# A change to a kernel

A Trainium2 kernel in raw Bass. Each change is traced through the code before it is run; then its result is given, and at the end why.

## The inputs

From the reference program:

~~~python
D_MODEL = 1024
BATCH = 1
SEQ = 1024
DEPTH = 2
CTX_LEN = 256
GRID_W = 64
NA_HEADS = 4
NA_HEAD_DIM = 64
NA_WIN_R = 8
NA_WIN_C = 16
WA_HEADS = 4
WA_KV_HEADS = 2
WA_HEAD_DIM = 64
WA_WINDOW = 128
WA_BLOCK = 128
GLA_HEADS = 4
GLA_DK = 64
GLA_DV = 128
GLA_GATE_RANK = 16
GLA_GATE_TAU = 16.0
GLA_CHUNK = 64
NA_WIDTH = NA_HEADS * NA_HEAD_DIM
WA_Q_WIDTH = WA_HEADS * WA_HEAD_DIM
WA_KV_WIDTH = WA_KV_HEADS * WA_HEAD_DIM
GLA_QK_WIDTH = GLA_HEADS * GLA_DK
GLA_V_WIDTH = GLA_HEADS * GLA_DV
MIX_WIDTH = NA_WIDTH + WA_Q_WIDTH + GLA_V_WIDTH
IN_WIDTH = 3 * NA_WIDTH + WA_Q_WIDTH + 2 * WA_KV_WIDTH + 2 * GLA_QK_WIDTH + 2 * GLA_V_WIDTH + 2 * GLA_GATE_RANK
FF_DIM = 2816
FF_CONV = 3
ROPE_THETA = 10000.0
EPS = 1e-6
kernel_name = 'hybrid_na_swa_gla_dit_trunk'
_drawn_inputs = setup_inputs
def setup_inputs(seed: int = 0) -> dict:
    key = jax.random.key(seed)
    ks = jax.random.split(key, 20)
    def nrm(k, shape, scale):
        return jax.random.normal(k, shape, jnp.float32) * scale
    return {
        'x': nrm(ks[0], (BATCH, SEQ, D_MODEL), 1.0),
        'c': nrm(ks[1], (BATCH, D_MODEL), 1.0),
        'ctx': nrm(ks[2], (BATCH, CTX_LEN, D_MODEL), 1.0),
        'c_ctx': nrm(ks[3], (D_MODEL,), 1.0),
        'w_mod': nrm(ks[4], (DEPTH, D_MODEL, 6 * D_MODEL), 0.5 * D_MODEL ** -0.5),
        'b_mod': nrm(ks[5], (DEPTH, 6 * D_MODEL), 0.02),
        'norm1_g': 1.0 + nrm(ks[6], (DEPTH, D_MODEL), 0.05),
        'norm2_g': 1.0 + nrm(ks[7], (DEPTH, D_MODEL), 0.05),
        'w_in': nrm(ks[8], (DEPTH, D_MODEL, IN_WIDTH), D_MODEL ** -0.5),
        'na_rpb': nrm(ks[9], (DEPTH, NA_HEADS, 2 * NA_WIN_R - 1, 2 * NA_WIN_C - 1), 0.1),
        'wa_sink': nrm(ks[10], (DEPTH, WA_HEADS), 0.5),
        'gla_gate_w': nrm(ks[11], (DEPTH, 2, GLA_GATE_RANK, GLA_QK_WIDTH), GLA_GATE_RANK ** -0.5),
        'gla_gate_b': nrm(ks[12], (DEPTH, 2, GLA_QK_WIDTH), 0.1),
        'gla_norm_g': 1.0 + nrm(ks[13], (DEPTH, GLA_DV), 0.05),
        'w_out': nrm(ks[14], (DEPTH, MIX_WIDTH, D_MODEL), MIX_WIDTH ** -0.5),
        'ffn_w_up': nrm(ks[15], (DEPTH, D_MODEL, 2 * FF_DIM), D_MODEL ** -0.5),
        'ffn_conv_w': nrm(ks[16], (DEPTH, FF_CONV, FF_DIM), FF_CONV ** -0.5),
        'ffn_conv_b': nrm(ks[17], (DEPTH, FF_DIM), 0.02),
        'ffn_w_down': nrm(ks[18], (DEPTH, FF_DIM, D_MODEL), FF_DIM ** -0.5),
        'final_norm_g': 1.0 + nrm(ks[19], (D_MODEL,), 0.05),
    }
def setup_inputs(seed=0):
    import zlib
    import numpy as np
    out = dict(_drawn_inputs(seed))
    spreads = {}
    factors = {'norm1_g': 2.794,
     'na_rpb': 8.0,
     'wa_sink': 64.0,
     'gla_gate_b': 6.297,
     'gla_norm_g': 5.349,
     'ffn_conv_b': 8.0,
     'norm2_g': 4.789}
    for name, (base, spread) in spreads.items():
        noise = np.random.default_rng([zlib.crc32(name.encode()), seed]).standard_normal(out[name].shape)
        drawn = base * np.exp(spread * noise) if base else spread * noise
        out[name] = jnp.asarray(drawn.astype(out[name].dtype))
    for name, factor in factors.items():
        out[name] = (out[name] * factor).astype(out[name].dtype)
    return out
~~~

## The kernel

This version passes the check below. Parts that the changes do not touch are left out, as marked.

~~~python
from contextlib import ExitStack
import numpy as np
import concourse.bass as bass
from concourse import mybir
F32 = mybir.dt.float32
F32R = mybir.dt.float32r
ALU = mybir.AluOpType
ACT = mybir.ActivationFunctionType
AX = mybir.AxisListType.X
P = 128
D = 1024
KT = D // P
DEPTH = 2
SEQ = 1024
CTX = 256
T = SEQ + CTX
# ... lines 17 to 19 left out
EPS = 1e-6
TAU = 16.0
HEADS = 4
CHUNK = 64
NCH = T // CHUNK
# ... lines 25 to 30 left out
def chunks(n):
    return [(c, min(512, n - c)) for c in range(0, n, 512)]
def segments(n):
    return [(0, SEQ, 0)] + ([(SEQ, CTX, 1)] if n > SEQ else [])
def build(nc, io, out):
    ctx = ExitStack()
    with ctx:
        def sb(name, shape, dt=F32):
            return ctx.enter_context(nc.sbuf_tensor(name, shape, dt))
        def shared(*specs):
            with ExitStack() as s:
                return [s.enter_context(nc.sbuf_tensor(n, shp, dt)) for n, shp, dt in specs]
# ... lines 43 to 46 left out
        def sem(name):
            if name not in sems:
                run = name.split("_")[0]
                if run in RUNS:
                    bank = banks[RUNS.index(run) % 2]
                    used = sum(1 for k in sems if k.split("_")[0] == run)
                    if used == len(bank):
                        bank.append(ctx.enter_context(nc.semaphore(f"bank{RUNS.index(run) % 2}_{used}")))
                    sems[name] = bank[used]
                else:
                    sems[name] = ctx.enter_context(nc.semaphore(name))
            return sems[name]
        proj_fm = nc.dram_tensor("proj_fm", (NFM * P, T), F32, kind="Internal").ap()
        proj_tm = nc.dram_tensor("proj_tm", (NTOK, P, NTM), F32, kind="Internal").ap()
        mix_fm = nc.dram_tensor("mix_fm", (KT, P, T), F32, kind="Internal").ap()
        x = sb("x", [P, KT, T])
        mod = sb("mod", [P, DEPTH * 48, 2])
        bmod = sb("bmod", [P, DEPTH * 48])
        gains = sb("gains", [P, 2 * DEPTH + 1, KT])
        coef = sb("coef", [P, DEPTH * 2, KT, 2])
# ... lines 67 to 72 stand in the diff
        conv_b = sb("conv_b", [P, DEPTH, NFF])
        wm, rows = shared(("wm", [P, 3, KT, 512], F32), ("rows", [2, DEPTH * 48 * P], F32))
        dense = ctx.enter_context(ExitStack())
# ... lines 76 to 83 stand in the diff
            ("w2_raw", [P, KT, HALF], F32), ("w2_hi", [P, KT, HALF], F32R), ("w2_lo", [P, KT, HALF], F32R),
            ("stage2", [P, 2, HALF], F32))
        (fw_raw, fw_hi, fw_lo, hid_hi, hid_lo, G, cv) = shared(
            ("fw_raw", [P, 3, KT * P], F32),
            ("fw_hi", [P, 4, KT * P], F32R), ("fw_lo", [P, 4, KT * P], F32R),
            ("hid_hi", [P, 2, T], F32R), ("hid_lo", [P, 2, T], F32R), ("G", [P, T + 4], F32), ("cv", [P, T + 4], F32))
        dense.close()
        (k_raw, k_sw, k_hi, k_lo, v_att, bias_t, Pm, PT, q_blk, q_swb, qb, mx, nmax, sums, tot, rec, o_att, o_st,
         rope_c, rope_s) = shared(
            ("k_raw", [P, 2, T], F32), ("k_sw", [P, 2, SEQ], F32),
# ... lines 94 to 111 left out
        ps = ctx.enter_context(nc.psum_tensor("ps", [P, 8, 512], F32))
        flat = ps[:, :, :].rearrange("p b n -> p (b n)")
        phase_done = sem("phase_done")
        count = {}
        def end_phase(eng, name, run=None):
# ... lines 117 to 135 left out
        def mod_act(act):
# ... lines 137 to 139 left out
            with act.Fori(0, NU // 3) as i:
                for u in range(3):
                    act.wait_ge(sem("row_done"), i * 3 + u + 4)
                    act.copy(rows[:, bass.ts(i * 3 + u, 512)], ps[0:2, u, :]).then_inc(sem("row_out"), 1)
        def mod_pe(pe):
            pe.sem_inc(sem("row_done"), 3)
            pe.wait_ge(sem("silu_ready"), 1)
            with pe.Fori(0, NU // 3) as i:
                for u in range(3):
                    pe.wait_ge(sem(f"wm_in{u}"), i * 16 + 16)
                    pe.wait_ge(sem("row_out"), i * 3 + u + 1)
                    for k in range(KT):
# ... lines 152 to 158 stand in the diff
        def mod_dve(dve):
            dve.wait_ge(sem("mod_t"), 1)
            dve.tensor_tensor(mod[:], ps[:, 4, 0:DEPTH * 96].rearrange("p (t s) -> p t s", s=2),
                              bmod[:].unsqueeze(2).broadcast_to([P, DEPTH * 48, 2]), ALU.add).then_inc(sem("mod_v"), 1)
            dve.wait_ge(sem("mod_v"), 1)
            for l in range(DEPTH):
                for w in range(2):
                    t0 = l * 48 + (3 * w + 1) * KT
                    dve.scalar_tensor_tensor(coef[:, 2 * l + w], mod[:, t0:t0 + KT, :], 1.0,
                                             gains[:, 2 * l + w, :].unsqueeze(2).broadcast_to([P, KT, 2]),
                                             ALU.add, ALU.mult)
# ... lines 170 to 223 stand in the diff
            act.copy(w_hi[:, u, :], w_raw[:, u, :]).then_inc(sem(s + "w_hi"), 1)
        def tile_split_pool(pool, s, t, u):
            pool.wait_ge(sem(s + "w_hi"), t + 1)
            pool.tensor_tensor(w_lo[:, u, :], w_raw[:, u, :], w_hi[:, u, :], ALU.subtract).then_inc(sem(s + "w_lo"), 1)
        def tile_load(sp, s, t, u, src, raw_free):
            if raw_free is not None:
                sp.wait_ge(sem(s + "w_lo"), raw_free)
            sp.dma_start(w_raw[:, u:u + 1, :], src[bass.ts(t, 1)].rearrange("o p n -> p o n"))\
              .then_inc(sem(f"{s}w_in{u}"), 16)
        def tile_pe(pe, s, t, u, tn):
            pe.wait_ge(sem(s + "w_lo"), t + 1)
            pe.wait_ge(sem(s + "evac"), t + 1)
            wh = w_hi[:, u, :].rearrange("p (k m) -> p k m", m=P)
            wl = w_lo[:, u, :].rearrange("p (k m) -> p k m", m=P)
            cs = chunks(tn)
            for c, n in cs:
                o = flat[:, u * 1536 + c:u * 1536 + c + n]
                for k in range(KT):
                    pe.matmul(o, wh[:, k], h_hi[:, k, c:c + n], start=(k == 0), stop=False)
                    pe.matmul(o, wh[:, k], h_lo[:, k, c:c + n], start=False, stop=False)
                    mm = pe.matmul(o, wl[:, k], h_hi[:, k, c:c + n], start=False, stop=(k == KT - 1))
            mm.then_inc(sem(s + "w_free"), 1)
# ... lines 246 to 280 left out
        def proj_act(act, l):
            s = f"p{l}_"
            for half in range(2):
# ... lines 284 to 286 left out
                act.wait_ge(sem(s + "w2_in"), 16 * (half + 1))
                if half:
                    act.wait_ge(sem(s + "w2_free"), 1)
                act.copy(w2_hi[:], w2_raw[:]).then_inc(sem(s + "w2_hi"), 1)
        def proj_pool(pool, l):
            s = f"p{l}_"
            for half in range(2):
                with pool.Fori(4 * half, 4 * half + 4) as i:
                    for u in range(2):
                        tile_split_pool(pool, s, i * 2 + u, u)
                pool.wait_ge(sem(s + "w2_hi"), half + 1)
                pool.tensor_tensor(w2_lo[:], w2_raw[:], w2_hi[:], ALU.subtract).then_inc(sem(s + "w2_lo"), 1)
        def proj_pe(pe, l):
            s = f"p{l}_"
            pe.sem_inc(sem(s + "w_free"), 2)
            for half in range(2):
                with pe.Fori(4 * half, 4 * half + 4) as i:
                    for u in range(2):
                        tile_pe(pe, s, i * 2 + u, u, T)
                pe.wait_ge(sem(s + "w2_lo"), half + 1)
                for j in range(NTOK):
                    pe.wait_ge(sem(s + "evac2"), half * NTOK + j + 1)
                    tok = slice(j * P, (j + 1) * P)
                    o = ps[:, 6 + j % 2, 0:HALF]
                    for k in range(KT):
                        pe.matmul(o, h_hi[:, k, tok], w2_hi[:, k, :], start=(k == 0), stop=False)
                        pe.matmul(o, h_lo[:, k, tok], w2_hi[:, k, :], start=False, stop=False)
                        mm = pe.matmul(o, h_hi[:, k, tok], w2_lo[:, k, :], start=False, stop=(k == KT - 1))
                    mm.then_inc(sem(s + "done2"), 1)
                pe.wait_ge(sem(s + "done2"), NTOK * (half + 1))
                pe.sem_inc(sem(s + "w2_free"), 1)
        def proj_dve(dve, l):
            s = f"p{l}_"
            dve.sem_inc(sem(s + "evac"), 2)
            dve.sem_inc(sem(s + "evac2"), 2)
            def tile(t, u, first):
                dve.wait_ge(sem(s + "w_free"), t + 3)
                if not first:
                    dve.wait_ge(sem(f"{s}st_out{u}"), 8 * t + (0 if u == 0 else -8))
                dve.tensor_copy(stage[:, u, :], flat[:, u * 1536:u * 1536 + T]).then_inc(sem(s + "staged"), 1)
                dve.wait_ge(sem(s + "staged"), t + 1)
                dve.sem_inc(sem(s + "evac"), 1)
# ... lines 329 to 572 left out
        def att_pe(pe, l, kind):
# ... lines 574 to 601 left out
            def weigh(n, u, h, geom):
# ... lines 603 to 612 left out
                at = 256 * u + h * 64
                ntile = nl // P + 2
                for t in range(ntile):
                    kt = (w0 + t) if t < nl // P else SEQ // P + t - nl // P
                    mm = pe.matmul(ps[:, 6, at:at + 64], PT[:, h % 2, t * P:(t + 1) * P],
# ... lines 618 to 621 left out
            def turn_out(n, u):
# ... lines 623 to 625 left out
                for g in range(2):
                    mm = pe.transpose(ps[:, 7, g * P:(g + 1) * P], o_att[:, u, g * P:(g + 1) * P], ident[:])
                mm.then_inc(sem(s + "o_turned"), 1)
            def body(n, u, here, nxt):
                nl = KW[kind] * P if here[1] else 0
                for h in range(HEADS):
# ... lines 632 to 638 left out
                    elif not (isinstance(n, int) and n == 0):
                        turn_out(n - 1, 1 - u)
                weigh(n, u, HEADS - 1, here)
            for h in range(2):
                scores(0, 0, h, (att_window(kind, 0), True))
# ... lines 644 to 650 stand in the diff
            to = T if l == 0 else SEQ
            sp.dma_start(lr, proj_fm[LR * P:LR * P + 32, :]).then_inc(sem(s + "lr_in"), 16)
            sp.dma_start(gw[:], io["gate_w"][l].rearrange("h r c -> r h c")).then_inc(sem(s + "lr_in"), 16)
            sp.dma_start(gb[:], io["gate_b"][l]).then_inc(sem(s + "lr_in"), 16)
# ... lines 655 to 657 left out
            def head(h):
                u = h % 2
                if h >= 2:
                    sp.wait_ge(sem(s + "qpp"), h - 1)
                    sp.wait_ge(sem(s + "kp"), h - 1)
                for dup in range(2):
                    half = slice(64 * dup, 64 * dup + 64)
# ... lines 665 to 670 left out
                if h >= 2:
                    sp.wait_ge(sem(s + "y"), h - 1)
                    sp.dma_start(mix_fm[4 + h - 2, :, 0:to], oT[:, h - 2, 0:to]).then_inc(sem(s + "y_out"), 16)
                sp.dma_start(gate[:, u, 0:to], proj_fm[(G_OUT + h) * P:(G_OUT + h + 1) * P, 0:to]).then_inc(sem(s + "gate_in"), 16)
# ... lines 675 to 679 left out
            for h in range(HEADS - 2, HEADS):
                sp.wait_ge(sem(s + "y"), h + 1)
                sp.dma_start(mix_fm[4 + h, :, 0:to], oT[:, h, 0:to]).then_inc(sem(s + "y_out"), 16)
            sp.wait_ge(sem(s + "y_out"), 16 * HEADS)
        def gla_act(act, l):
# ... lines 685 to 700 stand in the diff
                if h >= 1:
                    act.wait_ge(sem(s + "kp"), h)
                    act.wait_ge(sem(s + "qp"), h)
                act.activation(ek[:], b[:], ACT.Exp, scale=-1.0 / TAU).then_inc(sem(s + "ek"), 1)
                act.activation(eq[:], b[:], ACT.Exp, scale=1.0 / TAU).then_inc(sem(s + "eq"), 1)
                act.activation(d_ref[:, u], c_ref[:], ACT.Exp, scale=1.0 / TAU)
                act.activation(d_last[:, u], b_last[:], ACT.Exp, scale=1.0 / TAU)
                act.activation(d_lr[:, u], dif[:], ACT.Exp, scale=1.0 / TAU).then_inc(sem(s + "decay"), 1)
            def turned(h):
                for r, n in enumerate(ROUNDS):
                    act.wait_ge(sem(s + "kt"), h * 3 + r + 1)
                    act.copy(kT[:, h % 2, 4 * r:4 * r + n, :], ps[:, 5, 0:n * P].rearrange("p (j c) -> p j c", c=P))\
                       .then_inc(sem(s + "kt_out"), 1)
# ... lines 714 to 742 stand in the diff
            no = to // P
            pe.wait_ge(sem(s + "lr_in"), 48)
            for h in range(HEADS):
                if h >= 2:
                    pe.wait_ge(sem(s + "abs"), h - 1)
                    pe.wait_ge(sem(s + "min"), h - 1)
                at = 1536 * (h % 2)
                for c, n in chunks(T):
                    mm = pe.matmul(flat[:, at + c:at + c + n], gw[:, h, :], lr[:, c:c + n], start=True, stop=True)
                mm.then_inc(sem(s + "logit"), 1)
            def turn(h):
                pe.wait_ge(sem(s + "kp"), h + 1)
                for r, n in enumerate(ROUNDS):
                    if 3 * h + r:
                        pe.wait_ge(sem(s + "kt_out"), h * 3 + r)
                    for j in range(n):
                        t = 4 * r + j
                        mm = pe.transpose(ps[:, 5, j * P:(j + 1) * P], kp[:, h % 2, t * P:(t + 1) * P], ident[:])
                    mm.then_inc(sem(s + "kt"), 1)
            pe.wait_ge(sem(s + "abs"), HEADS)
            pe.wait_ge(sem(s + "min"), HEADS)
            turn(0)
            for h in range(HEADS):
                u = h % 2
                pe.wait_ge(sem(s + "v_in"), 16 * (h + 1))
                pe.wait_ge(sem(s + "qp"), h + 1)
                for r, n in enumerate(ROUNDS):
                    if 3 * h + r:
                        pe.wait_ge(sem(s + "att_out"), h * 3 + r)
                    for j in range(2 * n):
# ... lines 773 to 775 left out
                        mm = pe.matmul(ps[0:CHUNK, 7, j * CHUNK:(j + 1) * CHUNK], kp[64:P, u, cols], qp[64:P, u, cols], start=True, stop=True)
# ... lines 777 to 779 left out
                        pe.wait_ge(sem(s + "u_out"), h * 3 + r)
                    for j in range(n):
                        t = 4 * r + j
                        pe.matmul(ps[:, 3, j * P:(j + 1) * P], kT[0:64, u, t, :], v_g[0:64, u, t, :], start=True, stop=True)
                        mm = pe.matmul(ps[:, 4, j * P:(j + 1) * P], kT[64:P, u, t, :], v_g[64:P, u, t, :], start=True, stop=True)
# ... lines 785 to 790 left out
                    pe.wait_ge(sem(s + "var"), h)
                pe.wait_ge(sem(s + "att_out"), h * 3 + 3)
                pe.wait_ge(sem(s + "state_f"), (h + 1) * (NCH - 1))
                pe.wait_ge(sem(s + "state_b"), (h + 1) * (NCH - 1))
                pe.wait_ge(sem(s + "qpp"), h + 1)
                for t in range(no):
# ... lines 797 to 799 left out
                    for e in range(2):
                        ch = 2 * t + e
                        mm = pe.matmul(flat[:, ch * CHUNK:(ch + 1) * CHUNK], S[:, ch, :],
                                       qpp[:, u, ch * CHUNK:(ch + 1) * CHUNK], start=False, stop=(e == 1))
                mm.then_inc(sem(s + "o"), 1)
            squares(pe, s, HEADS - 1, to)
        def squares(pe, s, h, to):
            pe.wait_ge(sem(s + "o_out"), h + 1)
            pe.wait_ge(sem(s + "sq"), h + 1)
            for c, n in chunks(to):
                mm = pe.matmul(flat[:, c:c + n], ones[:], var[:, c:c + n], start=True, stop=True)
            mm.then_inc(sem(s + "ssq"), 1)
        order_f = list(range(NCH_LAT, NCH)) + list(range(NCH_LAT))
        order_b = list(range(NCH - 1, NCH_LAT - 1, -1)) + list(range(NCH_LAT - 1, -1, -1))
        def gla_states(eng, s, h, half, order, name):
            eng.wait_ge(sem(s + "u_out"), h * 3 + 3)
            eng.wait_ge(sem(s + "decay"), h + 1)
            if h:
                eng.wait_ge(sem(s + "o"), h)
            for m in range(NCH - 1):
                a, c = order[m], order[m + 1]
                if m:
                    eng.wait_ge(sem(s + name), h * (NCH - 1) + m)
                eng.scalar_tensor_tensor(S[half, c, :], S[half, a, :], d_last[half, h % 2, a:a + 1], U[half, a, :],
                                         ALU.mult, ALU.add).then_inc(sem(s + name), 1)
        def gla_pool(pool, l):
            s = f"g{l}_"
            pool.memset(S[0:64, order_f[0], :], 0.0).then_inc(sem(s + "zeroed"), 1)
            pool.wait_ge(sem(s + "zeroed"), 1)
            pool.memset(S[64:P, order_b[0], :], 0.0).then_inc(sem(s + "zeroed"), 1)
            pool.wait_ge(sem(s + "zeroed"), 2)
            pool.memset(att_f[:], 0.0).then_inc(sem(s + "zeroed"), 1)
            pool.memset(att_b[:], 0.0).then_inc(sem(s + "zeroed"), 1)
            def keys(h):
                pool.wait_ge(sem(s + "qk_in"), 64 * (h + 1))
                pool.wait_ge(sem(s + "ek"), h + 1)
                pool.tensor_tensor(kp[:, h % 2], kd[:, h % 2, :], ek[:], ALU.mult).then_inc(sem(s + "kp"), 1)
            def queries(h):
                u = h % 2
                pool.wait_ge(sem(s + "eq"), h + 1)
                pool.tensor_tensor(qp[:, u], qd[:, u, :], eq[:], ALU.mult).then_inc(sem(s + "qp"), 1)
                pool.wait_ge(sem(s + "qp"), h + 1)
# ... lines 842 to 864 stand in the diff
            bc = b[:].rearrange("p (n c) -> p n c", c=CHUNK)
            mid = CHUNK // 2
# ... lines 867 to 871 left out
            def scan(h):
                g = oT[:, h, :]
                dve.wait_ge(sem(s + "sub"), h + 1)
                if h == 0:
                    dve.wait_ge(sem(s + "mask_in"), 48)
                else:
                    dve.wait_ge(sem(s + "decay"), h)
                chain(dve.tensor_tensor_scan(b[0:64, :], smask[0:64, :], g[0:64, :], 0.0, ALU.mult, ALU.add))
                chain(dve.tensor_tensor_scan(b[64:P, ::-1], smask[64:P, ::-1], g[64:P, ::-1], 0.0, ALU.mult, ALU.add))
            def against_middle(h):
                chain(dve.tensor_copy(c_ref[0:64, :], bc[0:64, :, mid - 1]))
                chain(dve.tensor_copy(c_ref[64:P, :], bc[64:P, :, mid]))
                chain(dve.tensor_copy(b_last[0:64, :], bc[0:64, :, CHUNK - 1]))
                chain(dve.tensor_copy(b_last[64:P, :], bc[64:P, :, 0]))
                chain(dve.tensor_tensor(dif[:], b_last[:], c_ref[:], ALU.subtract))
                chain(dve.tensor_tensor(bc, bc, c_ref[:].unsqueeze(2).broadcast_to([P, NCH, CHUNK]), ALU.subtract))
                dve.tensor_scalar(b[:], b[:], -CLAMP, CLAMP, ALU.max, ALU.min).then_inc(sem(s + "x"), 1)
            U2 = U[:].rearrange("p (j e) c -> p j e c", e=2)
            def round_out(h, r, n):
                dve.wait_ge(sem(s + "att"), h * 3 + r + 1)
                for dst, bank, m in ((att_f, 6, mask_f), (att_b, 7, mask_b)):
                    src = ps[0:CHUNK, bank, 0:2 * n * CHUNK].rearrange("p (j e c) -> p j e c", e=2, c=CHUNK)
                    for e in range(2):
                        ins = dve.tensor_tensor(dst[64 * e:64 * e + 64, 4 * r:4 * r + n, 64 * e:64 * e + 64],
                                                src[:, :, e, :], m[:].unsqueeze(1).broadcast_to([CHUNK, n, CHUNK]), ALU.mult)
# ... lines 897 to 899 left out
                for e in range(2):
                    ins = dve.tensor_tensor(U2[:, 4 * r:4 * r + n, e, :],
# ... lines 902 to 938 stand in the diff
        def wo_sp(sp, l):
            s = f"o{l}_"
            tn = wo_tn(l)
            tile_load(sp, s, 0, 0, io["w_out"][l], None)
            tile_load(sp, s, 1, 1, io["w_out"][l], None)
            for k in range(KT):
                if k >= 2:
                    sp.wait_ge(sem(s + "y_lo"), k - 1)
                sp.dma_start(stage[:, k % 2, 0:tn], mix_fm[k, :, 0:tn]).then_inc(sem(f"{s}y_in{k % 2}"), 16)
            with sp.Fori(0, 3) as i:
                for u in range(2):
                    tile_load(sp, s, i * 2 + u + 2, u, io["w_out"][l], i * 2 + u + 1)
        def wo_act(act, l):
            s = f"o{l}_"
            tn = wo_tn(l)
            for t in range(2):
                tile_split_act(act, s, t, t)
            for k in range(KT):
                act.wait_ge(sem(f"{s}y_in{k % 2}"), 16 * (k // 2 + 1))
                act.copy(h_hi[:, k, 0:tn], stage[:, k % 2, 0:tn]).then_inc(sem(s + "y_hi"), 1)
            with act.Fori(1, 4) as i:
                for u in range(2):
                    tile_split_act(act, s, i * 2 + u, u)
        def wo_pool(pool, l):
            s = f"o{l}_"
            tn = wo_tn(l)
            for t in range(2):
                tile_split_pool(pool, s, t, t)
            with pool.Fori(1, 4) as i:
                for u in range(2):
                    tile_split_pool(pool, s, i * 2 + u, u)
        def wo_pe(pe, l):
            s = f"o{l}_"
            pe.sem_inc(sem(s + "w_free"), 2)
            pe.wait_ge(sem(s + "y_lo"), KT)
            with pe.Fori(0, 4) as i:
                for u in range(2):
                    tile_pe(pe, s, i * 2 + u, u, wo_tn(l))
        def wo_dve(dve, l):
            s = f"o{l}_"
            tn = wo_tn(l)
            dve.sem_inc(sem(s + "evac"), 2)
            for k in range(KT):
                dve.wait_ge(sem(s + "y_hi"), k + 1)
                dve.tensor_tensor(h_lo[:, k, 0:tn], stage[:, k % 2, 0:tn], h_hi[:, k, 0:tn], ALU.subtract)\
                   .then_inc(sem(s + "y_lo"), 1)
            with dve.Fori(0, 4) as i:
                for u in range(2):
                    t = i * 2 + u
                    dve.wait_ge(sem(s + "w_free"), t + 3)
                    for c, n, g in segments(tn):
                        xs = x[:, bass.ts(t, 1), c:c + n].rearrange("p o n -> p (o n)")
                        ins = dve.scalar_tensor_tensor(xs, flat[:, u * 1536 + c:u * 1536 + c + n],
                                                       mod[:, bass.ds(t + l * 48 + 2 * KT, 1), g:g + 1].rearrange("p o n -> p (o n)"),
                                                       xs, ALU.mult, ALU.add)
                    ins.then_inc(sem(s + "evac"), 1)
# ... lines 995 to 997 left out
        def ffn_sp(sp, l):
            s = f"u{l}_"
            with sp.Fori(0, NFF) as i:
                for kind in range(3):
                    src = io["w_up"][l] if kind < 2 else io["w_down"][l]
                    at = i * 2 + kind if kind < 2 else i
# ... lines 1004 to 1012 left out
        def ffn_act(act, l):
            s = f"u{l}_"
            tn = wo_tn(l)
            def split(i, kind, slot):
                act.wait_ge(sem(f"{s}w_in{kind}"), i * 16 + 16)
                act.wait_ge(sem(f"{s}w_free{kind}"), i + 1)
                act.copy(fw_hi[:, slot, :], fw_raw[:, kind, :]).then_inc(sem(f"{s}w_hi{kind}"), 1)
            def tile(i, u, down, last):
                split(i, VALUE, 1)
                split(i, DOWN, 2 + u)
                for j, (c, n) in enumerate(chunks(tn)):
                    act.wait_ge(sem(f"{s}gate{j}"), i + 1)
                    act.wait_ge(sem(s + "conv_free"), i + 1) if j == 0 else None
                    at = c + 1 if c < SEQ else c + 3
# ... lines 1027 to 1030 left out
                act.activation(cv[:, 1:tn + 3 if tn > SEQ else tn + 1], cv[:, 1:tn + 3 if tn > SEQ else tn + 1], ACT.Gelu,
                               bias=conv_b[:, l, bass.ds(i, 1)]).then_inc(sem(s + "gelu"), 1)
# ... lines 1033 to 1047 left out
            def split(i, kind, slot):
                pool.wait_ge(sem(f"{s}w_hi{kind}"), i + 1)
                pool.tensor_tensor(fw_lo[:, slot, :], fw_raw[:, kind, :], fw_hi[:, slot, :], ALU.subtract)\
                    .then_inc(sem(f"{s}w_lo{kind}"), 1)
                pool.wait_ge(sem(f"{s}w_lo{kind}"), i + 1)
                pool.sem_inc(sem(f"{s}raw_free{kind}"), 1)
            def tile(i, u, down, last):
                split(i, VALUE, 1)
                split(i, DOWN, 2 + u)
                if not last:
                    split(i + 1, GATE, 0)
                for j, (c, n) in enumerate(chunks(tn)):
                    at = c + 1 if c < SEQ else c + 3
                    pool.wait_ge(sem(f"{s}hid_hi{j}"), i + 1)
                    pool.tensor_tensor(hid_lo[:, u, c:c + n], cv[:, at:at + n], hid_hi[:, u, c:c + n], ALU.subtract)\
                        .then_inc(sem(f"{s}hid_lo{j}"), 1)
                pool.wait_ge(sem(f"{s}hid_lo{len(chunks(tn)) - 1}"), i + 1)
                pool.sem_inc(sem(s + "conv_free"), 1)
# ... lines 1066 to 1291 left out
def lay_out(inp):
    a = {k: np.asarray(v) for k, v in inp.items()}
    c = np.ascontiguousarray
    L = DEPTH
    io = {}
# ... lines 1297 to 1303 left out
    at, cut = 0, {}
# ... lines 1305 to 1321 left out
    gb = np.zeros((L, P, HEADS, 1), np.float32)
# ... lines 1323 to 1364 left out
def kernel(**inputs):
# ... lines 1366 to 1369 left out
    io = {k: nc.dram_tensor(f"in_{k}", v.shape, F32, kind="ExternalInput").ap() for k, v in arrays.items()}
# ... lines 1371 to 1374 left out
~~~

## The check

Each version is built for the chip and then run in the instruction-level simulator with its race detector on. The run must end, and the outputs must be finite and agree with the reference within bounds. A version can fail by a data race, a semaphore race, a deadlock, NaN or inf, wrong values, a read of memory that it has not written, or a refusal by the build. The simulator fills memory that was never written with NaN and refuses most reads of bytes that still belong to an earlier tile. The race detector takes semaphore waits and drains, with what follows from them, as order. Queue order serves between TensorE's matmuls and transposes, except in the row-tile case below; on another engine it does not order a compute instruction's write after an earlier compute instruction's read, whatever the distance. It also counts as data races, when nothing orders them, two engines on one PSUM bank and 32-partition quadrant, reads included; two matmuls from different row tiles of one tiling mode into one bank and quadrant; and two Pool instructions in which different Q7 cores both read or both write the same 16 partitions, the cores being counted from each operand's start partition. A wait on an engine's compute instruction covers its earlier compute instructions. Most reads of SBUF or PSUM bytes last written under another tensor's name are refused, padding included.

## Change 1, to the kernel above

~~~diff
--- before.py
+++ after.py
@@ -67,6 +67,7 @@
         silu_c = sb("silu_c", [P, KT, 2])
         ident = sb("ident", [P, P])
         ones = sb("ones", [P, P])
+        eps = sb("eps", [P, 1])
         sinks = sb("sinks", [P, DEPTH, 2, HEADS])
         gla_gain = sb("gla_gain", [P, DEPTH])
         conv_w = sb("conv_w", [P, DEPTH, NFF, 3])
@@ -76,8 +77,8 @@
         h_hi = dense.enter_context(nc.sbuf_tensor("h_hi", [P, KT, T], F32R))
         h_lo = dense.enter_context(nc.sbuf_tensor("h_lo", [P, KT, T], F32R))
         (sq, rstd, nt, nfull, fo) = shared(
-            ("sq", [P, 2, T], F32),
-            ("rstd", [P, T], F32), ("nt", [P, 2, T], F32), ("nfull", [P, 2, T], F32), ("fo", [P, 2, T], F32))
+            ("sq", [P, 4, T], F32),
+            ("rstd", [P, T], F32), ("nt", [P, 4, T], F32), ("nfull", [P, 2, T], F32), ("fo", [P, 2, T], F32))
         (w_raw, w_hi, w_lo, stage, w2_raw, w2_hi, w2_lo, stage2) = shared(
             ("w_raw", [P, 2, KT * P], F32),
             ("w_hi", [P, 2, KT * P], F32R), ("w_lo", [P, 2, KT * P], F32R), ("stage", [P, 2, T], F32),
@@ -152,7 +153,7 @@
                         mm = pe.matmul(ps[0:2, u, :], silu_c[:, k, :], wm[:, u, k, :], start=(k == 0), stop=(k == KT - 1))
                     mm.then_inc(sem("row_done"), 1)
             pe.wait_ge(sem("row_out"), 3 + NU)
-            pe.wait_ge(sem("consts"), 1)
+            pe.wait_ge(sem("consts"), 2)
             for t in range(DEPTH * 48):
                 mm = pe.transpose(ps[:, 4, 2 * t:2 * t + 2], rows[:, t * P:(t + 1) * P], ident[0:2, 0:2])
             mm.then_inc(sem("mod_t"), 1)
@@ -170,54 +171,80 @@
         def mod_pool(pool):
             pool.memset(ident[:], 0.0).then_inc(sem("ident_0"), 1)
             pool.memset(ones[:], 1.0)
+            pool.memset(eps[:], EPS).then_inc(sem("consts"), 1)
             pool.wait_ge(sem("ident_0"), 1)
             pool.affine_select(out=ident[:], in_=ident[:], compare_op=ALU.not_equal, fill=1.0, base=0,
                                pattern=[[-1, P]], channel_multiplier=1).then_inc(sem("consts"), 1)
+        def norm_tokens(l, w):
+            return T if (l == 0 or w == 0) else SEQ
         def norm_pe(pe, s, tn):
-            for k in range(KT):
-                pe.wait_ge(sem(s + "sq"), k + 1)
+            for p in range(KT // 2):
+                pe.wait_ge(sem(s + "pair"), p + 1)
                 for c, n in chunks(tn):
-                    mm = pe.matmul(flat[:, c:c + n], ones[:], sq[:, k % 2, c:c + n], start=(k == 0), stop=(k == KT - 1))
+                    mm = pe.matmul(flat[:, c:c + n], ones[:], sq[:, 2 * (p % 2), c:c + n], start=(p == 0), stop=(p == KT // 2 - 1))
                 mm.then_inc(sem(s + "sq_used"), 1)
         def norm_act_head(act, s, tn):
             for k in range(KT):
-                if k >= 2:
-                    act.wait_ge(sem(s + "sq_used"), k - 1)
-                act.activation(sq[:, k % 2, :tn], x[:, k, :tn], ACT.Square).then_inc(sem(s + "sq"), 1)
-            act.wait_ge(sem(s + "var"), 1)
-            act.activation(rstd[:, :tn], rstd[:, :tn], ACT.Sqrt).then_inc(sem(s + "std"), 1)
+                if k >= 4:
+                    act.wait_ge(sem(s + "sq_used"), k // 2 - 1)
+                act.activation(sq[:, k % 4, :tn], x[:, k, :tn], ACT.Square).then_inc(sem(s + "sq"), 1)
+            act.wait_ge(sem("consts"), 2)
+            act.wait_ge(sem(s + "sq_used"), KT // 2)
+            act.activation(rstd[:, :tn], flat[:, :tn], ACT.Ln, scale=1.0 / D, bias=eps[:]).then_inc(sem(s + "ln"), 1)
+            act.wait_ge(sem(s + "ln"), 1)
+            act.activation(rstd[:, :tn], rstd[:, :tn], ACT.Exp, scale=-0.5).then_inc(sem(s + "rstd"), 1)
         def norm_dve_head(dve, s, tn):
-            dve.wait_ge(sem(s + "sq_used"), KT)
-            dve.tensor_scalar(rstd[:, :tn], flat[:, :tn], 1.0 / D, EPS, ALU.mult, ALU.add).then_inc(sem(s + "var"), 1)
-            dve.wait_ge(sem(s + "std"), 1)
-            dve.reciprocal(rstd[:, :tn], rstd[:, :tn]).then_inc(sem(s + "rstd"), 1)
+            for p in range(KT // 2):
+                dve.wait_ge(sem(s + "sq"), 2 * p + 2)
+                a, b_ = sq[:, 2 * (p % 2), :tn], sq[:, 2 * (p % 2) + 1, :tn]
+                dve.tensor_tensor(a, a, b_, ALU.add).then_inc(sem(s + "pair"), 1)
             dve.wait_ge(sem(s + "rstd"), 1)
         def norm_act(act, l, w):
-            s, tn = f"n{l}{w}_", T if (l == 0 or w == 0) else SEQ
+            s, tn = f"n{l}{w}_", norm_tokens(l, w)
             norm_act_head(act, s, tn)
             for k in range(KT):
                 act.wait_ge(sem(s + "xn"), k + 1)
-                if k >= 2:
-                    act.wait_ge(sem(s + "lo"), k - 1)
+                odd = k % 2
+                if odd and k >= 4:
+                    act.wait_ge(sem(s + "lo_odd"), k // 2 - 1)
                 for c, n, g in segments(tn):
-                    a = act.activation(nfull[:, k % 2, c:c + n], nt[:, k % 2, c:c + n], ACT.Identity,
-                                       bias=mod[:, l * 48 + 3 * w * KT + k, g:g + 1], scale=coef[:, 2 * l + w, k, g:g + 1])
-                a.then_inc(sem(s + "full"), 1)
-                act.wait_ge(sem(s + "full"), k + 1)
-                act.copy(h_hi[:, k, :tn], nfull[:, k % 2, :tn]).then_inc(sem(s + "hi"), 1)
+                    dst = nfull[:, (k // 2) % 2, c:c + n] if odd else h_hi[:, k, c:c + n]
+                    a = act.activation(dst, nt[:, k % 4, c:c + n], ACT.Identity,
+                                       bias=mod[:, l * 48 + 3 * w * KT + k, g:g + 1])
+                if odd:
+                    a.then_inc(sem(s + "full"), 1)
+                    act.wait_ge(sem(s + "full"), k // 2 + 1)
+                    act.copy(h_hi[:, k, :tn], nfull[:, (k // 2) % 2, :tn]).then_inc(sem(s + "hi_odd"), 1)
+                else:
+                    a.then_inc(sem(s + "hi_even"), 1)
         def norm_dve(dve, l, w):
-            s, tn = f"n{l}{w}_", T if (l == 0 or w == 0) else SEQ
+            s, tn = f"n{l}{w}_", norm_tokens(l, w)
             norm_dve_head(dve, s, tn)
+            def low(k):
+                dve.wait_ge(sem(s + "hi_even"), k // 2 + 1)
+                for c, n, g in segments(tn):
+                    i = dve.scalar_tensor_tensor(h_lo[:, k, c:c + n], nt[:, k % 4, c:c + n],
+                                                 mod[:, l * 48 + 3 * w * KT + k, g:g + 1], h_hi[:, k, c:c + n],
+                                                 ALU.add, ALU.subtract)
+                i.then_inc(sem(s + "lo_even"), 1)
             for k in range(KT):
-                if k >= 2:
-                    dve.wait_ge(sem(s + "full"), k - 1)
-                dve.tensor_tensor(nt[:, k % 2, :tn], x[:, k, :tn], rstd[:, :tn], ALU.mult).then_inc(sem(s + "xn"), 1)
+                if k >= 4:
+                    if k % 2:
+                        dve.wait_ge(sem(s + "full"), k // 2 - 1)
+                    else:
+                        dve.wait_ge(sem(s + "lo_even"), k // 2 - 1)
+                for c, n, g in segments(tn):
+                    i = dve.scalar_tensor_tensor(nt[:, k % 4, c:c + n], x[:, k, c:c + n], coef[:, 2 * l + w, k, g:g + 1],
+                                                 rstd[:, c:c + n], ALU.mult, ALU.mult)
+                i.then_inc(sem(s + "xn"), 1)
+                if k % 2:
+                    low(k - 1)
         def norm_pool(pool, l, w):
-            s, tn = f"n{l}{w}_", T if (l == 0 or w == 0) else SEQ
-            for k in range(KT):
-                pool.wait_ge(sem(s + "hi"), k + 1)
-                pool.tensor_tensor(h_lo[:, k, :tn], nfull[:, k % 2, :tn], h_hi[:, k, :tn], ALU.subtract)\
-                    .then_inc(sem(s + "lo"), 1)
+            s, tn = f"n{l}{w}_", norm_tokens(l, w)
+            for k in range(1, KT, 2):
+                pool.wait_ge(sem(s + "hi_odd"), k // 2 + 1)
+                pool.tensor_tensor(h_lo[:, k, :tn], nfull[:, (k // 2) % 2, :tn], h_hi[:, k, :tn], ALU.subtract)\
+                    .then_inc(sem(s + "lo_odd"), 1)
         def tile_split_act(act, s, t, u):
             act.wait_ge(sem(f"{s}w_in{u}"), 8 * t + (16 if u == 0 else 8))
             act.wait_ge(sem(s + "w_free"), t + 1)
@@ -644,7 +671,7 @@
             att_each(pe, l, kind, body)
             turn_out((10 if l == 0 else 8) - 1, 1)
         lr = U[0:32].rearrange("p n c -> p (n c)")[:, 0:T]
-        logs = [kp[:, 0], kp[:, 1], qp[:, 0], qp[:, 1]]
+        logs = [kp[:, 0], kp[:, 1], qp[:, 1], var[:]]
         ROUNDS = (4, 4, 2)
         def gla_sp(sp, l):
             s = f"g{l}_"
@@ -685,16 +712,18 @@
             s = f"g{l}_"
             to = T if l == 0 else SEQ
             act.wait_ge(sem(s + "lr_in"), 48)
-            for h in range(HEADS):
-                act.wait_ge(sem(s + "logit"), h + 1)
-                at = 1536 * (h % 2)
-                act.activation(logs[h], flat[:, at:at + T], ACT.Abs, bias=gb[:, h, :]).then_inc(sem(s + "abs"), 1)
-            for h in range(HEADS):
-                act.wait_ge(sem(s + "abs"), h + 1)
-                act.activation(logs[h], logs[h], ACT.Exp, scale=-1.0).then_inc(sem(s + "exp"), 1)
-            for h in range(HEADS):
-                act.wait_ge(sem(s + "exp"), h + 1)
-                act.activation(logs[h], logs[h], ACT.Ln, bias=1.0).then_inc(sem(s + "log"), 1)
+            def logs_of(heads):
+                for h in heads:
+                    act.wait_ge(sem(s + "logit"), h + 1)
+                    at = 1536 * (h % 2)
+                    act.activation(logs[h], flat[:, at:at + T], ACT.Abs, bias=gb[:, h, :]).then_inc(sem(s + "abs"), 1)
+                for h in heads:
+                    act.wait_ge(sem(s + "abs"), h + 1)
+                    act.activation(logs[h], logs[h], ACT.Exp, scale=-1.0).then_inc(sem(s + "exp"), 1)
+            def logs_end(heads):
+                for h in heads:
+                    act.wait_ge(sem(s + "exp"), h + 1)
+                    act.activation(logs[h], logs[h], ACT.Ln, bias=1.0).then_inc(sem(s + "log"), 1)
             def scale(h):
                 u = h % 2
                 act.wait_ge(sem(s + "x"), h + 1)
@@ -714,29 +743,38 @@
             def square(h):
                 act.wait_ge(sem(s + "o_out"), h + 1)
                 if h:
-                    act.wait_ge(sem(s + "y_step"), 2 * h)
+                    act.wait_ge(sem(s + "y_step"), h)
                 act.activation(var[:, 0:to], oT[:, h, 0:to], ACT.Square).then_inc(sem(s + "sq"), 1)
             def silu(h):
                 act.wait_ge(sem(s + "gate_in"), 16 * (h + 1))
                 act.activation(gate[:, h % 2, 0:to], gate[:, h % 2, 0:to], ACT.Silu).then_inc(sem(s + "gate"), 1)
-            def root(h):
+            def rstd_of(h):
+                act.wait_ge(sem(s + "ssq"), h + 1)
+                act.activation(var[:, 0:to], flat[:, 0:to], ACT.Ln, scale=1.0 / P, bias=eps[:]).then_inc(sem(s + "var"), 1)
                 act.wait_ge(sem(s + "var"), h + 1)
-                act.activation(var[:, 0:to], var[:, 0:to], ACT.Sqrt).then_inc(sem(s + "std"), 1)
+                act.activation(var[:, 0:to], var[:, 0:to], ACT.Exp, scale=-0.5).then_inc(sem(s + "std"), 1)
+            logs_of([0])
+            logs_end([0])
+            logs_of(range(1, HEADS))
             scale(0)
+            logs_end(range(1, HEADS))
             turned(0)
             for h in range(HEADS):
                 if h:
                     square(h - 1)
-                    silu(h - 1)
-                    root(h - 1)
                 if h + 1 < HEADS:
                     scale(h + 1)
+                if h:
+                    rstd_of(h - 1)
+                if h + 1 < HEADS:
                     turned(h + 1)
+                if h:
+                    silu(h - 1)
                 act.wait_ge(sem(s + "o"), h + 1)
                 act.mul(oT[:, h, 0:to], flat[:, 0:to], 0.125).then_inc(sem(s + "o_out"), 1)
             square(HEADS - 1)
+            rstd_of(HEADS - 1)
             silu(HEADS - 1)
-            root(HEADS - 1)
         def gla_pe(pe, l):
             s = f"g{l}_"
             to = T if l == 0 else SEQ
@@ -842,23 +880,25 @@
                 pool.wait_ge(sem(s + "decay"), h + 1)
                 pool.tensor_tensor(qpp[:, u].rearrange("p (n c) -> p n c", c=CHUNK), qp[:, u].rearrange("p (n c) -> p n c", c=CHUNK),
                                    d_ref[:, u].unsqueeze(2).broadcast_to([P, NCH, CHUNK]), ALU.mult).then_inc(sem(s + "qpp"), 1)
-            pool.wait_ge(sem(s + "sub"), HEADS)
+            pool.wait_ge(sem(s + "sub"), 1)
             keys(0)
             queries(0)
+            pool.wait_ge(sem(s + "sub"), HEADS)
             for h in range(HEADS):
                 if h + 1 < HEADS:
                     keys(h + 1)
                     queries(h + 1)
+                gla_states(pool, s, h, slice(64, P), order_b, "state_b")
         def gla_dve(dve, l):
             s = f"g{l}_"
             to = T if l == 0 else SEQ
             dve.wait_ge(sem(s + "lr_in"), 48)
-            for h in range(HEADS):
+            def minimum(h):
                 dve.wait_ge(sem(s + "logit"), h + 1)
                 dve.wait_ge(sem(s + "abs"), h + 1)
                 at = 1536 * (h % 2)
                 dve.tensor_scalar(oT[:, h, :], flat[:, at:at + T], gb[:, h, :], 0.0, ALU.add, ALU.min).then_inc(sem(s + "min"), 1)
-            for h in range(HEADS):
+            def log_decay(h):
                 dve.wait_ge(sem(s + "log"), h + 1)
                 dve.wait_ge(sem(s + "min"), h + 1)
                 dve.tensor_tensor(oT[:, h, :], oT[:, h, :], logs[h], ALU.subtract).then_inc(sem(s + "sub"), 1)
@@ -902,37 +942,36 @@
                                             ps[:, 3 + e, 0:n * P].rearrange("p (j c) -> p j c", c=P),
                                             d2[:, 4 * r:4 * r + n, e].unsqueeze(2).broadcast_to([P, n, P]), ALU.mult)
                 ins.then_inc(sem(s + "u_out"), 1)
-            def variance(h):
-                dve.wait_ge(sem(s + "ssq"), h + 1)
-                dve.tensor_scalar(var[:, 0:to], flat[:, 0:to], 1.0 / P, EPS, ALU.mult, ALU.add).then_inc(sem(s + "var"), 1)
             def finish(h):
                 o = oT[:, h, 0:to]
                 dve.wait_ge(sem(s + "std"), h + 1)
-                dve.reciprocal(var[:, 0:to], var[:, 0:to]).then_inc(sem(s + "y_step"), 1)
-                dve.wait_ge(sem(s + "y_step"), 2 * h + 1)
                 dve.tensor_tensor(o, o, var[:, 0:to], ALU.mult).then_inc(sem(s + "y_step"), 1)
-                dve.wait_ge(sem(s + "y_step"), 2 * h + 2)
+                dve.wait_ge(sem(s + "y_step"), h + 1)
                 dve.wait_ge(sem(s + "gate"), h + 1)
                 dve.scalar_tensor_tensor(o, o, gla_gain[:, l:l + 1], gate[:, h % 2, 0:to], ALU.mult, ALU.mult)\
                    .then_inc(sem(s + "y"), 1)
+            minimum(0)
+            log_decay(0)
+            minimum(1)
             scan(0)
             against_middle(0)
+            for h in range(2, HEADS):
+                minimum(h)
+            for h in range(1, HEADS):
+                log_decay(h)
             dve.wait_ge(sem(s + "zeroed"), 4)
             for h in range(HEADS):
                 dve.wait_ge(sem(s + "decay"), h + 1)
+                if h + 1 < HEADS:
+                    scan(h + 1)
+                    against_middle(h + 1)
                 if h:
                     dve.wait_ge(sem(s + "o"), h)
                 for r, n in enumerate(ROUNDS):
                     round_out(h, r, n)
-                    if h + 1 < HEADS and r < 2:
-                        (scan, against_middle)[r](h + 1)
-                    if h and r == 1:
-                        variance(h - 1)
                 gla_states(dve, s, h, slice(0, 64), order_f, "state_f")
-                gla_states(dve, s, h, slice(64, P), order_b, "state_b")
                 if h:
                     finish(h - 1)
-            variance(HEADS - 1)
             finish(HEADS - 1)
         def wo_tn(l):
             return T if l == 0 else SEQ
~~~

### Trace

1. Diff, in order.
 - New `eps` [P, 1].
 - `sq` and `nt` grow from 2 to 4 slots of T.
 - `consts` now has two increments (eps memset, affine_select); `mod_pe` waits for 2.
 - Norm head: DVE adds pairs of `sq`, PE sums 4 pairs into banks 0-2, ACT makes `rstd` by Ln and Exp.
 - Norm body: `nt` = x·coef·rstd on DVE. Even k go ACT → `h_hi`, DVE → `h_lo`; odd k go through `nfull` and Pool.
 - GLA: `logs` = kp0, kp1, qp1, var. ACT is split into `logs_of`/`logs_end`; `rstd_of` replaces `root` and DVE's `variance`; `y_step` counts one per head.
 - Pool starts at `sub` >= 1 and runs the backward `gla_states` on partitions 64-127. DVE keeps the forward half, with scan and middle moved earlier.

2. Space. The norm group was 10240+5120+3·10240 = 46080 B and becomes 66560 B. `shared` closes its stack on return, so groups overlay. The ffn group already takes 12288+2·16384+2·10240+2·5136 = 75808 B at the level of the whole dense region, which alone holds 81920 B of `h_hi`/`h_lo` besides. The w group holds 24576+10240 B plus four HALF-sized tensors. HALF is not printed, so no exact total can be formed.

3. `consts`. The eps memset gives one and the affine_select one. Both printed waits want 2, the sum of all increments, so they cover `eps`, `ones` and `ident`.

4. Norm head slots. k=4 and k=5 wait `sq_used` >= 1, and k=6 and k=7 wait >= 2. Does k=5 overwrite slot 1 while DVE reads it for pair 0? PE's first matmul waited `pair` >= 1, and DVE's add carries that increment, so `sq_used` >= 1 covers the read. The last trip, p=3, uses slots 2 and 3 with `sq` >= 8. ACT's Ln reads banks 0-2 after `sq_used` >= 4 and nobody else reads them. Ln then Exp with scale -0.5 gives (mean+eps)^-0.5, and the Exp waits `ln`.

5. Norm body. `nt` slot 0 at k=4: ACT's read precedes `hi_even` 1, `low(0)` follows it, and DVE waits `lo_even` >= 1. At k=5 slot 1 waits `full` >= 1, ACT's read for k=1. k=6 and k=7 wait for 2 of the same. `nfull` slot 0 at k=5 waits `lo_odd` >= 1, and Pool had waited `hi_odd` 1. `low(k-1)` is reached after `xn` k, so ACT is never starved. Values: (nt+mod) − h_hi is the low part. This is sound.

6. GLA logs. PE's head 2 logits wait `abs` >= 1 and `min` >= 1. DVE runs minimum(0), log_decay(0), minimum(1), then scan(0). Could ACT stall in `logs_of(range(1, HEADS))`? Abs of head 3 needs `min` >= 2, which DVE issues before scan(0); `log` 1 was given earlier. `scale(0)` needs `x` 1, given before DVE waits on `log` 2. No cycle. Pool's keys(0) overwrites kp0 after `sub` >= 1, its last log reader; qp0 is no longer a log buffer, and keys(1)/queries(1) come after `sub` >= 4.

7. d_last across engines. ACT's scale(2) overwrites slot 0, which Pool's states of head 0 read. `kp` >= 2 and `qp` >= 2 do not cover those states, as keys(1) and queries(1) are issued before them. However, ACT has waited `o` >= 1, and PE issued that after `pe.wait_ge(sem(s + "state_b"), (h + 1) * (NCH - 1))` = 19. The same `o` wait protects U[64:P] from DVE's next round_out, and S.

8. Neighbours on Pool of the new `gla_states(pool, s, h, slice(64, P), order_b, "state_b")`. At h=0 the queue holds keys(1), then in queries(1) `qp[:, 1]`, a wait, then the `qpp[:, 1]` multiply over partitions 0-127, then the state loop. Its instructions start at partition 64. Counted from the start partition, cores 0-3 serve 64-127 in the state step, while cores 4-7 serve 64-127 in the multiply. Both instructions read, and both write, those partitions.

9. Is the multiply finished before the first state step? The waits between are `u_out` >= 3, `decay` >= 1, and no `o` wait at h=0; m=0 has no `state_b` wait. `u_out` 3 comes from DVE's round_out(0), fed by PE on `qp` >= 1, `v_in` 16 and the head 0 kT. `decay` 1 is ACT's scale(0). The completion of `qpp` number 2 feeds PE's `qpp` >= h+1 at head 1's output and SP's head(3), neither upstream of `u_out` 3. Even a `kp` >= 2 wait in PE's hidden lines would only cover keys(1), which is earlier than the multiply.

10. Would queue order serve? The Trainium skill's GPSIMD Engine Reference states that consecutive Pool instructions are not a barrier between Q7 cores; a core goes on to the next instruction while others are still in the last. The surrounding code treats this as real: after `pool.memset(S[64:P, ...])` comes `pool.wait_ge(sem(s + "zeroed"), 2)` before the full-height `att_f` memset. No such wait stands between qpp and the states. The same gap recurs at h=1: `o` >= 1 and `u_out` 6 need `qpp` 1 and head 1's `qp`, not `qpp` 3.

11. The other direction, states then keys(2): keys(2) waits `ek` >= 3, from scale(2), after `o` >= 1 and thus `state_b` 19. Ordered.

12. Remaining places. square(h) waits `y_step` >= h, the multiply of finish(h-1) that reads var. rstd_of(h-1) needs `ssq` h before turned(h+1). The hidden PE order matters there, but the old ACT code also placed root(h-1), which hung on `ssq`, ahead of turned(h+1), so PE squares must already come first. Silu is issued before finish needs `gate`. No cycle shows.

13. Weighing. The norm rewrite, log split and buffer hazards close. The unordered pair of Pool instructions, the qpp multiply of head 1 and the first backward state step of head 0, is left open by every printed wait and exists on every schedule. The detector is expected to report it as a data race in layer 0's GLA phase, ahead of any value comparison.

Verdict before the run: it fails with a data race (chance of passing: 14 in 100).

### Result

The version was refused by the build.

~~~text
ValueError: I-15798: Engine Pool is invalid for TensorScalarPtr instruction. Must be DVE. A scalar_tensor_tensor runs only on the Vector engine (DVE), and the compiler refuses the program. Use nc.vector.scalar_tensor_tensor
  line 1310, in build: @block.gpsimd
  line 1321, in _: gla_pool(pool, l)
  line 891, in gla_pool: gla_states(pool, s, h, slice(64, P), order_b, "state_b")
  line 861, in gla_states: eng.scalar_tensor_tensor(S[half, c, :], S[half, a, :], d_last[half, h % 2, a:a + 1], U[half, a, :],
~~~

## Trying a fix

The message refuses one instruction form: `eng.scalar_tensor_tensor` in `gla_states`, lowered as TensorScalarPtr, runs only on DVE. The change's line `gla_states(pool, s, h, slice(64, P), order_b, "state_b")` passes Pool as `eng`; line 891 is that call and 861 the instruction. The trace looked at the order of this call, not at its legality. The recurrence is S[c] = S[a] * d_last + U[a], so Pool needs a multiply and an add, each a `tensor_tensor` like its other ones, with the [64, 1] decay broadcast over P columns. The add reads what the multiply wrote, so a wait must part them, and PE must count 2 * 19 increments per head. Moving the call back to DVE would give up the split. No other printed Pool line uses this form. Steps 8 to 10 also name an unordered `qpp` multiply before the states; a wait for min(h + 2, HEADS) closes it.

~~~diff
--- before.py
+++ after.py
@@ -830,5 +830,5 @@
                 pe.wait_ge(sem(s + "att_out"), h * 3 + 3)
                 pe.wait_ge(sem(s + "state_f"), (h + 1) * (NCH - 1))
-                pe.wait_ge(sem(s + "state_b"), (h + 1) * (NCH - 1))
+                pe.wait_ge(sem(s + "state_b"), 2 * (h + 1) * (NCH - 1))
                 pe.wait_ge(sem(s + "qpp"), h + 1)
                 for t in range(no):
@@ -889,5 +889,18 @@
                     keys(h + 1)
                     queries(h + 1)
-                gla_states(pool, s, h, slice(64, P), order_b, "state_b")
+                pool.wait_ge(sem(s + "qpp"), min(h + 2, HEADS))
+                pool.wait_ge(sem(s + "u_out"), h * 3 + 3)
+                pool.wait_ge(sem(s + "decay"), h + 1)
+                if h:
+                    pool.wait_ge(sem(s + "o"), h)
+                for m in range(NCH - 1):
+                    a, c = order_b[m], order_b[m + 1]
+                    done = 2 * (h * (NCH - 1) + m)
+                    if m:
+                        pool.wait_ge(sem(s + "state_b"), done)
+                    pool.tensor_tensor(S[64:P, c, :], S[64:P, a, :], d_last[64:P, h % 2, a:a + 1].broadcast_to([64, P]),
+                                       ALU.mult).then_inc(sem(s + "state_b"), 1)
+                    pool.wait_ge(sem(s + "state_b"), done + 1)
+                    pool.tensor_tensor(S[64:P, c, :], S[64:P, c, :], U[64:P, a, :], ALU.add).then_inc(sem(s + "state_b"), 1)
         def gla_dve(dve, l):
             s = f"g{l}_"
~~~

In the state steps Pool now issues only `tensor_tensor`, and every product is waited for before its add. `state_b` reaches 38 per head, which PE awaits. The `qpp` wait names a multiply already queued on Pool, so it adds no cycle. No tensor and no semaphore is added. Remaining risks are a left-out wait on `state_b` with the old count, and a fault in the rewritten norm or log order that the refusal hid. The printed waits close there, so passing is likelier than not. Chance of passing: 76 in 100.

The patched version passed the check.

The run confirms that Pool accepts the two `tensor_tensor` steps, and it shows no fault left for the check; the patched version was not run on a chip. The patch cures the fault for the check and keeps the backward half on Pool. It gives up the fused multiply-add: each step is two instructions with a wait between. The `qpp` wait was not tested alone, so the run does not show that it was needed.

## Why change 1 failed

The deciding rule comes from the message: `scalar_tensor_tensor` is not a Pool instruction, whatever the semaphores say. The first such call, at h=0 and m=0, is enough. Before the change both calls of `gla_states` came from `gla_dve` with `dve` as the engine, and that alone kept the body legal.

On a chip. The build refuses this version, so no program exists and nothing reaches a chip.

The trace in hindsight. Step 8 went wrong. It quoted `gla_states(pool, s, h, slice(64, P), order_b, "state_b")` and counted Q7 cores for it, assuming that Pool may issue the instruction inside. Legality for the engine comes before ordering, and no step tested it. The printed code gave the hint: every other `scalar_tensor_tensor` in it is issued by `dve`, while the compute instructions that Pool issues are `memset`, `affine_select` and `tensor_tensor`. The `eng` parameter hid the move, since the instruction's own line is unchanged.

Steps 9, 10 and 13 expected a data race between head 1's `qpp` multiply and head 0's first state step. The build stopped before any simulation, so no run showed that race. The printed waits do leave the pair open, but step 13 was wrong to rank it first. The patched version orders the pair with its wait on `qpp`, so its pass does not tell whether the detector would have reported it.

The byte counts of step 2 recount correctly. Steps 3 to 7 and 11 concern ordering that the refused build never reached.

To carry over. When a change passes a different engine to a helper that takes the engine as a parameter, check each instruction in the helper's body for legality on that engine before tracing its order. An instruction the rest of the kernel issues from one engine only is the first to question.
